# A change to a kernel

A Trainium2 kernel in Tile. Each change is traced through the code before it is run; then its result is given, and at the end why.

## The inputs

From the reference program:

~~~python
D_MODEL = 1024
BATCH = 1
SEQ = 256
DEPTH = 2
D_SSD = D_MODEL
SSD_HEADDIM = 64
SSD_HEADS = D_SSD // SSD_HEADDIM
SSD_GROUPS = 4
HEADS_PER_GROUP = SSD_HEADS // SSD_GROUPS
SSD_STATE = 128
CHUNK = 128
CONV_WIDTH = 3
CONV_XBC = D_SSD + 2 * SSD_GROUPS * SSD_STATE
D_SC = D_MODEL
SC_GROUPS = 16
D_MIX = D_SSD + D_SC
D_FF = ((8 * D_MODEL // 3 + 255) // 256) * 256
RMS_EPS = 1e-5
DT_MIN = 1e-3
DT_MAX = 1e-1
IN_COLS = D_SSD + CONV_XBC + 2 * SSD_HEADS + 3 * D_SC
SPLIT_POINTS = (D_SSD,
                D_SSD + CONV_XBC,
                D_SSD + CONV_XBC + SSD_HEADS,
                D_SSD + CONV_XBC + 2 * SSD_HEADS,
                D_SSD + CONV_XBC + 2 * SSD_HEADS + D_SC,
                D_SSD + CONV_XBC + 2 * SSD_HEADS + 2 * D_SC)
kernel_name = 'bidir_hybrid_ssd_shortconv_convffn'
_first_inputs = setup_inputs
_narrow_inputs = setup_inputs
~~~

The reference program's inputs, by name, type and shape:

~~~text
x: float32 [1, 256, 1024]
w_in: float32 [2, 1024, 6176]
conv_xbc_w: float32 [2, 3, 2048]
conv_xbc_b: float32 [2, 2048]
dt_bias_f: float32 [2, 16]
dt_bias_b: float32 [2, 16]
a_log_f: float32 [2, 16]
a_log_b: float32 [2, 16]
d_skip: float32 [2, 16]
ssd_norm_w: float32 [2, 1024]
sc_conv_w: float32 [2, 3, 1024]
w_out: float32 [2, 2048, 1024]
norm1_w: float32 [2, 1024]
norm2_w: float32 [2, 1024]
w_ffn_up: float32 [2, 1024, 5632]
ffn_conv_w: float32 [2, 3, 5632]
ffn_conv_b: float32 [2, 5632]
w_ffn_down: float32 [2, 2816, 1024]
final_norm_w: float32 [1024]
~~~

## The kernel

This version passes the check below.

~~~python
import itertools
from contextlib import ExitStack
import numpy as np
import concourse.bass as bass
import concourse.tile as tile
from concourse import mybir
from concourse._compat import with_exitstack
F32 = mybir.dt.float32
F32R = mybir.dt.float32r
AF = mybir.ActivationFunctionType
ALU = mybir.AluOpType
PSUM = bass.MemoryType.PSUM
P = 128
L = 256
D = 1024
DEPTH = 2
HEADS = 16
GROUPS = 4
HPG = HEADS // GROUPS
D_FF = 2816
NFF = D_FF // P
EPS = 1e-5
KD = D // P
KC = 4
_PARTS = [("n1", 8), ("cw", 48), ("cb", 16), ("dsk", 8), ("gn", 8), ("sw", 24), ("n2", 8),
          ("fw", 132), ("fb", 44), ("fin", 8)]
COL, NPAR = {}, 0
for _n, _c in _PARTS:
    COL[_n] = NPAR
    NPAR += _c
TRIPLES = [(t, i) for i in range(4) for t in ("c", "v", "b")]
SILUS = [("B", 0), ("z", 0), ("B", 1), ("z", 1), ("C", 0), ("z", 2), ("C", 1), ("z", 3)] + [("x", i) for i in range(4)]
IN_ORDER = SILUS + TRIPLES
IN_BASE = {"z": 0, "x": 1024, "B": 2048, "C": 2560, "b": 3104, "c": 4128, "v": 5152}
DT_BASE = 3072
_STARTS = (1, 3, 3, 7, 9, 11, 11, 15, 17, 19, 19, 21, 21, 23, 24, 24)
HEADS_AT = {_n: _STARTS.count(_n) for _n in _STARTS}
HEAD_LAG = 4
NORM_LAG = 4
ROWS_AHEAD = 2
STAGES_AT = (3, 5, 7, 9)
SPLIT_FROM = 7
NORMS = {"n1": D, "n2": D, "fin": D, "gn": 2 * P}
NU = 4
LNEXP, SILU = "natural_log_exp_and_others", "silu_and_others"
AHEAD = 4
WARM = 12
LAG = 6
TAIL = 4
@with_exitstack
def hybrid_trunk(ctx: ExitStack, tc: tile.TileContext, xT, w_in, w_dt, w_out, w_up, w_dn, w_dnt,
                 par, hpar, ident_d, masks_d, out):
    nc = tc.nc
    const = ctx.enter_context(tc.tile_pool(name="const", bufs=1))
    wp = ctx.enter_context(tc.tile_pool(name="wp", bufs=4))
    act = ctx.enter_context(tc.tile_pool(name="act", bufs=28))
    kb = ctx.enter_context(tc.tile_pool(name="kb", bufs=10))
    kc2 = ctx.enter_context(tc.tile_pool(name="kc2", bufs=8))
    tmp = ctx.enter_context(tc.tile_pool(name="tmp", bufs=2))
    one = ctx.enter_context(tc.tile_pool(name="one", bufs=1))
    dram = ctx.enter_context(tc.tile_pool(name="dram", bufs=2, space=bass.MemoryType.DRAM))
    ps_mm = ctx.enter_context(tc.tile_pool(name="ps_mm", bufs=4, space=PSUM))
    ps_g = ctx.enter_context(tc.tile_pool(name="ps_g", bufs=4, space=PSUM))
    v, s = nc.vector, nc.scalar
    class te:
        last = None
        @classmethod
        def put(cls, i):
            if cls.last is not None:
                after(i, cls.last)
            cls.last = i
        @classmethod
        def matmul(cls, *args, **kw):
            cls.put(nc.tensor.matmul(*args, **kw))
        @classmethod
        def transpose(cls, *args):
            cls.put(nc.tensor.transpose(*args))
    def hilo(full, hi, lo):
        s.copy(hi, full)
        v.tensor_tensor(out=lo, in0=full, in1=hi.bitcast(F32), op=ALU.subtract)
    plan = []
    for l in range(DEPTH):
        ins = [(w_in[l, i, c], KC, 256) for i in range(len(IN_ORDER)) for c in range(2)]
        plan += ins[:1] + [(w_dt[l], KD, 32)] + ins[1:]
        plan += [(w_out[l, p, c], KC, 256) for p, c in OUT_ORDER]
        for kind, i in FFN_ORDER:
            plan += [(w_up[l, i, c], KC, 256) for c in range(2)] if kind == "up" else [(w_dn[l, i], 1, 1024)]
        plan += [(w_dnt[l, p], TAIL, 256) for p in range(4)]
    split = []
    pos = [0]
    tab = {"load": None, "uses": []}
    def after(a, b):
        tc.add_manual_dep(a.ins, b.ins.name,
                          mybir.DependencyInfo(mybir.DependencyClass.NoSync, mybir.DependencyReason.DATA),
                          reason="order on the engine")
    def table(name):
        load = s.preload_act_table_set(name)
        for i in tab["uses"] or [x for x in [tab["load"]] if x is not None]:
            after(load, i)
        tab["load"], tab["uses"] = load, []
    def lut(*args, **kw):
        i = s.activation(*args, **kw)
        after(i, tab["load"])
        tab["uses"].append(i)
    def issue(halves=1, between=lambda: None):
        src, kc, cols = plan[len(split)]
        n = kc * cols
        raw = wp.tile([P, KC * 256], F32, name="raw")
        wh = wp.tile([P, KC * 256], F32R, name="wh", bufs=7)
        if cols == 32:
            nc.sync.dma_start(out=raw[:, :n], in_=src)
            r3 = raw[:, :n].rearrange("p (k c) -> p k c", k=kc)
            w4 = wh[:, :2 * n].rearrange("p (k i c) -> p k i c", k=kc, i=2)
            hilo(r3, w4[:, :, 0, :], w4[:, :, 1, :])
            split.append((wh, None, kc, cols))
            return
        wl = wp.tile([P, KC * 256], F32R, name="wl", bufs=7)
        for i in range(halves):
            o = slice(i * n // halves, (i + 1) * n // halves)
            nc.sync.dma_start(out=raw[:, o], in_=src[:, o])
            hilo(raw[:, o], wh[:, o], wl[:, o])
            if i == 0:
                between()
        split.append((wh, wl, kc, cols))
    def chunk():
        while len(split) < min(len(plan), pos[0] + 1 + AHEAD):
            issue()
        got = split[pos[0]]
        split[pos[0]] = None
        pos[0] += 1
        return got
    def k1(name, dt=F32):
        t = kb.tile([P, L], dt, name=name, tag="k1")
        return t
    def k2(name, dt=F32):
        t = kc2.tile([P, 2, L], dt, name=name, tag="k2")
        return t
    def parts(name, dt=F32R):
        t = act.tile([P, 2, L], dt, name=name, tag="act")
        return t
    def bank(name):
        t = ps_g.tile([P, 2, L], F32, name=name, tag="g")
        return t
    table(LNEXP)
    h = [const.tile([P, 2, L], F32, name=f"h{p}") for p in range(4)]
    pars = [const.tile([P, NPAR], F32, name=f"pars{l}") for l in range(DEPTH)]
    wn = [const.tile([P, len(NORMS), 8], F32, name=f"wn{l}") for l in range(DEPTH)]
    ones = const.tile([P, P], F32, name="ones")
    v.memset(ones, 1.0)
    def load(p):
        nc.sync.dma_start(out=h[p], in_=xT[:, 2 * p:2 * p + 2, :])
    s.dma_start(out=pars[0][:, 0:8], in_=par[0, :, 0:8])
    load(0)
    issue(2, lambda: load(1))
    load(2)
    load(3)
    issue()
    issue(2)
    s.dma_start(out=pars[0][:, 8:], in_=par[0, :, 8:])
    warm = bank("warm")
    for _ in range(WARM):
        te.matmul(warm[:, 0, 0:P], ones, ones, start=True, stop=True)
    eps = const.tile([P, 1], F32, name="eps")
    v.memset(eps, EPS)
    hp = const.tile([64, 2 * DEPTH], F32, name="hp")
    nc.gpsimd.dma_start(out=hp, in_=hpar)
    ident = const.tile([P, P], F32, name="ident")
    masks = const.tile([P, 2, P], F32, name="masks")
    ea = const.tile([64, DEPTH], F32, name="ea")
    def constants():
        nc.gpsimd.dma_start(out=ident, in_=ident_d)
        nc.gpsimd.dma_start(out=masks, in_=masks_d)
        for l in range(1, DEPTH):
            nc.gpsimd.dma_start(out=pars[l], in_=par[l])
        lut(ea, hp[:, DEPTH:2 * DEPTH], AF.Exp)
    def scaled(l):
        for i, (name, n) in enumerate(NORMS.items()):
            a = s.activation(wn[l][:, i], pars[l][:, COL[name]:COL[name] + 8], AF.Identity, scale=-0.5 / n)
            if l:
                after(a, tab["uses"][-1])
    def wc(l, name, j):
        return wn[l][:, list(NORMS).index(name), j:j + 1]
    def pc(l, name, j):
        return pars[l][:, COL[name] + j:COL[name] + j + 1]
    def products(ps, wts, xs, first, last, js=None):
        wh, wl, kc, cols = wts
        for kk in range(kc):
            xh, xl = xs[kk]
            for j in js or range(cols // P):
                o = kk * cols + j * P
                a, b = wh[:, o:o + P], wl[:, o:o + P]
                f = first and kk == 0
                e = last and kk == kc - 1
                te.matmul(ps[:, j, :], a, xh, start=f and j == 0, stop=False, skip_group_check=True)
                te.matmul(ps[:, j, :], a, xl, start=False, stop=False, skip_group_check=True)
                te.matmul(ps[:, j, :], b, xh, start=False, stop=e, skip_group_check=True)
    def pair(xs, extra=None):
        ps = ps_mm.tile([P, 2, L], F32, name="mm")
        n = len(xs)
        for k in range(0, n, KC):
            products(ps, chunk(), xs[k:k + KC], k == 0, k + KC >= n)
            if extra is not None:
                extra(k)
        return ps
    def squares(p, src, acc):
        sq = k2("sq")
        s.activation(sq, src, AF.Square)
        if p == 0:
            return sq
        r = k2("sqa")
        v.tensor_tensor(out=r, in0=acc, in1=sq, op=ALU.add)
        return r
    def halves_sum(sq):
        r = k1("sqh")
        v.tensor_tensor(out=r, in0=sq[:, 0, :], in1=sq[:, 1, :], op=ALU.add)
        return r
    def rstd(sq, n, name, sq_on):
        tot = bank(name)[:, 0, :]
        te.matmul(tot, ones, sq, start=True, stop=True)
        r = tmp.tile([P, L], F32, name="rs1") if name == "tot" else k1("grs")
        return newton(tot, n, k1("ry"), k1("rt"), r, sq_on)
    def newton(tot, n, y, t, r, sq_on=s):
        lut(y, tot, AF.Ln, scale=1.0 / n, bias=eps)
        lut(y, y, AF.Exp, scale=-0.5)
        if sq_on is v:
            v.tensor_tensor(out=t, in0=y, in1=y, op=ALU.mult)
        else:
            s.activation(t, y, AF.Square)
        v.scalar_tensor_tensor(out=t, in0=tot, scalar=n * EPS, in1=t, op0=ALU.add, op1=ALU.mult)
        v.scalar_tensor_tensor(out=r, in0=t, scalar=-3.0 * n, in1=y, op0=ALU.add, op1=ALU.mult)
        return r
    def weighted(l, name):
        xs = []
        for p in range(4):
            hi, lo = parts("hwh"), parts("hwl")
            for j in range(2):
                w = pc(l, name, 2 * p + j)
                s.activation(hi[:, j, :], h[p][:, j, :], AF.Identity, scale=w)
                v.scalar_tensor_tensor(out=lo[:, j, :], in0=h[p][:, j, :], scalar=w,
                                       in1=hi[:, j, :].bitcast(F32), op0=ALU.mult, op1=ALU.subtract)
                xs.append((hi[:, j, :], lo[:, j, :]))
        return xs
    def normed(l, name, r):
        xs = []
        for p in range(4):
            hi, lo, n = parts("nh"), parts("nl"), k2("nf")
            for j in range(2):
                v.scalar_tensor_tensor(out=n[:, j, :], in0=h[p][:, j, :], scalar=wc(l, name, 2 * p + j),
                                       in1=r, op0=ALU.mult, op1=ALU.mult)
            hilo(n, hi, lo)
            xs += [(hi[:, j, :], lo[:, j, :]) for j in range(2)]
        return xs
    def both(r):
        return bass.AP(r.tensor, r.offset, [r.ap[0], [0, 2], r.ap[1]])
    class Norm:
        def __init__(self, l, name):
            self.l, self.name = l, name
            self.raw = weighted(l, name)
            self.sq = None
            for p in range(4):
                self.sq = squares(p, h[p], self.sq)
        def scale(self):
            if self.l == 0 and self.name == "n1":
                scaled(0)
            self.r = rstd(halves_sum(self.sq), D, "tot", v)
            self.full = normed(self.l, self.name, self.r)
        def whole(self):
            return pair(self.full)
        def take(self, ps, early):
            if not early:
                return [ps[:, 0, :], ps[:, 1, :]]
            u = k2("u")
            v.scalar_tensor_tensor(out=u, in0=ps, scalar=-0.5 / D, in1=both(self.r), op0=ALU.mult, op1=ALU.mult)
            return [u[:, 0, :], u[:, 1, :]]
        def pairs(self, extra=None):
            ps = [pair(self.raw, extra), pair(self.raw, lambda k: self.scale() if k == 0 else None)]
            for x in ps:
                yield self.take(x, True)
            for n in itertools.count(2):
                yield self.take(pair(self.raw if n < NU else self.full), n < NU)
    def conv(u, w0, w1, w2):
        acc = k1("cacc")
        s.activation(acc, u, AF.Identity, scale=w1)
        v.scalar_tensor_tensor(out=acc[:, 1:L], in0=u[:, 0:L - 1], scalar=w0, in1=acc[:, 1:L],
                               op0=ALU.mult, op1=ALU.add)
        v.scalar_tensor_tensor(out=acc[:, 0:L - 1], in0=u[:, 1:L], scalar=w2, in1=acc[:, 0:L - 1],
                               op0=ALU.mult, op1=ALU.add)
        return acc
    def taps(l, name, j, n):
        return [pc(l, name, i * n + j) for i in range(3)]
    def discretise(l, nm):
        ps = bank("dtp")
        wh = None
        def dots(k0):
            nonlocal wh
            if wh is None:
                wh = chunk()[0]
            for k in range(k0, k0 + KC):
                xh, xl = nm.raw[k]
                te.matmul(ps[0:64, 0, :], wh[:, k * 64:k * 64 + 64], xh, start=k == 0, stop=False, skip_group_check=True)
                te.matmul(ps[0:32, 0, :], wh[:, k * 64:k * 64 + 32], xl, start=False, stop=k == KD - 1,
                          skip_group_check=True)
        yield dots
        def row(name, dt=F32):
            return k1(name, dt)[0:64, 0:P]
        vv, q, z, z2, rl, a, cs = [row(n) for n in ("dv", "dq", "dz", "dz2", "drl", "da", "dcs")]
        rows = [one.tile([P, P], F32, name=f"rows{i}") for i in range(2)]
        blk = [slice(c * P, (c + 1) * P) for c in range(2)]
        qd = [slice(c * 32, (c + 1) * 32) for c in range(4)]
        src = k1("dsum")[0:32, :]
        s.copy(src, ps[32:64, 0, :])
        v.tensor_tensor(out=src, in0=src, in1=ps[0:32, 0, :], op=ALU.add)
        for c in range(2):
            v.scalar_tensor_tensor(out=vv[qd[c], :], in0=src[:, blk[c]], scalar=-0.5 / D, in1=nm.r[0:32, blk[c]],
                                   op0=ALU.mult, op1=ALU.mult)
        s.activation(q, vv, AF.Abs, bias=hp[:, l:l + 1])
        s.activation(rl, vv, AF.Relu, bias=hp[:, l:l + 1])
        lut(q, q, AF.Exp, scale=-1.0)
        yield
        v.tensor_scalar(out=z2, in0=q, scalar1=2.0, scalar2=None, op0=ALU.add)
        v.reciprocal(out=z, in_=z2)
        v.tensor_tensor(out=z, in0=z, in1=q, op=ALU.mult)
        v.tensor_tensor(out=z2, in0=z, in1=z, op=ALU.mult)
        yield
        v.tensor_scalar(out=q, in0=z2, scalar1=2.0 / 15, scalar2=None, op0=ALU.mult)
        for i in (13, 11, 9, 7, 5, 3):
            v.scalar_tensor_tensor(out=q, in0=q, scalar=2.0 / i, in1=z2, op0=ALU.add, op1=ALU.mult)
        v.scalar_tensor_tensor(out=q, in0=q, scalar=2.0, in1=z, op0=ALU.add, op1=ALU.mult)
        yield
        dt, rs = rows[0][0:64, :], row("drs")
        v.tensor_tensor(out=dt, in0=q, in1=rl, op=ALU.add)
        v.tensor_scalar(out=a, in0=dt, scalar1=ea[:, l:l + 1], scalar2=-1.0, op0=ALU.mult, op1=ALU.mult)
        v.tensor_tensor_scan(cs, ones[0:64, :], a, 0.0, ALU.mult, ALU.add)
        v.tensor_tensor_scan(rs[:, ::-1], ones[0:64, :], a[:, ::-1], 0.0, ALU.mult, ALU.add)
        yield
        keep = tc.keep_in_program_order
        keep(s.activation(rows[0][64:128, :], cs, AF.Identity, scale=-1.0))
        keep(s.activation(rows[1][0:64, :], rs, AF.Identity, scale=-1.0))
        keep(s.activation(rows[1][64:96, :], cs[qd[0], :], AF.Identity, scale=-1.0, bias=cs[qd[0], P - 1:P]))
        keep(s.activation(rows[1][96:128, :], rs[qd[1], :], AF.Identity, scale=-1.0, bias=rs[qd[1], 0:1]))
        dcs = dram.tile([HEADS, 2, L], F32, name="dcs")
        for c in range(2):
            for i, t in enumerate((cs, rs)):
                nc.gpsimd.dma_start(out=dcs[:, i, blk[c]], in_=t[32 * c + 16 * i:32 * c + 16 * i + 16, :])
        yield
        tp = bank("tp")[:, 0, :]
        for i in range(2):
            te.transpose(tp[:, blk[i]], rows[i], ident)
        tok = one.tile([P, L], F32, name="tok")
        s.copy(tok, tp)
        gt = one.tile([P, 2, HEADS], F32, name="gtok")
        def two(o):
            return bass.AP(tok.tensor, tok.offset + o, [tok.ap[0], [48, 2], [1, HEADS]])
        lut(gt, two(192), AF.Exp)
        v.tensor_tensor(out=gt, in0=gt, in1=two(0), op=ALU.mult)
        er = row("der")
        lut(er[qd[0], :], rs[qd[0], :], AF.Exp)
        lut(er[qd[1], :], cs[qd[1], :], AF.Exp)
        der = dram.tile([HEADS, L], F32, name="der")
        for c in range(2):
            nc.gpsimd.dma_start(out=der[:, blk[c]], in_=er[16 + 16 * c:32 + 16 * c, :])
        yield dcs, der, tok, gt
    def diag(t):
        return bass.AP(t.tensor, t.offset, [t.ap[0], [3 * P, 2], [1, P]])
    def group(l, g, xs, bt, ct, gt):
        tp = bank("xp").rearrange("p j l -> p (j l)")
        for c in range(2):
            for j in range(2):
                te.transpose(tp[:, c * L + j * P:c * L + (j + 1) * P], xs[g][:, j, c * P:(c + 1) * P], ident)
        xt = tmp.tile([P, 512], F32, name="xt")
        s.copy(xt, tp)
        sp = bank("sp").rearrange("p j l -> p (j l)")
        bb, cc = bt[g // 2][:, g % 2, :], ct[g // 2][:, g % 2, :]
        for c in range(2):
            te.matmul(sp[:, c * L:(c + 1) * L], bb[:, c * P:(c + 1) * P], cc, start=True, stop=True)
        sm = tmp.tile([P, 2, 2, P], F32, name="sm")
        so = tmp.tile([P, 2, P], F32, name="so")
        for i in range(2):
            v.tensor_tensor(out=sm[:, i], in0=diag(sp), in1=both(masks[:, i, :]), op=ALU.mult)
        s.copy(so, sp[:, P:3 * P].rearrange("p (c x) -> p c x", c=2))
        xg = tmp.tile([P, 2, HPG, 64], F32, name="xg")
        gg = gt[:, :, HPG * g:HPG * (g + 1)]
        v.tensor_tensor(out=xg, in0=xt.rearrange("p (c f x) -> p c f x", c=2, f=HPG),
                        in1=bass.AP(gg.tensor, gg.offset, list(gg.ap) + [[0, 64]]), op=ALU.mult)
        return xt, sm, so, xg
    def head(hd, bc, tok, grp):
        sm = grp[1]
        hb = HEADS + hd
        def col(c, q, hx):
            return tok[:, 64 * q + 32 * c + hx:64 * q + 32 * c + hx + 1]
        e, e2, w = [k1(n).rearrange("p (c x) -> p c x", c=2) for n in ("e", "e2", "w")]
        m = tmp.tile([P, 2, P], F32, name="m", bufs=5)
        for i, (t, hx) in enumerate(((e, hd), (e2, hb))):
            for c in range(2):
                s.activation(t[:, c, :], bc[:, i, c * P:(c + 1) * P], AF.Identity, bias=col(c, 1 + i, hx))
        v.tensor_tensor(out=e, in0=e, in1=e2, op=ALU.min)
        lut(e, e, AF.Exp)
        for c in range(2):
            s.activation(w[:, c, :], sm[:, 0, c, :], AF.Identity, scale=col(c, 0, hd))
            v.scalar_tensor_tensor(out=w[:, c, :], in0=sm[:, 1, c, :], scalar=col(c, 0, hb), in1=w[:, c, :],
                                   op0=ALU.mult, op1=ALU.add)
        v.tensor_tensor(out=m, in0=e, in1=w, op=ALU.mult)
        return m
    def head_out(hd, grp, m, py):
        xt, _, so, xg = grp
        i, f = hd % 2, hd % HPG
        for c in range(2):
            te.matmul(py[64 * i:64 * i + 64, 0, c * P:(c + 1) * P], xt[:, c * L + f * 64:c * L + (f + 1) * 64],
                      m[:, c, :], start=True, stop=True, skip_group_check=True)
        if i == 0:
            for c in range(2):
                te.matmul(py[:, 1, (1 - c) * P:(2 - c) * P], xg[:, c, f:f + 2, :].rearrange("p f x -> p (f x)"),
                          so[:, c, :], start=True, stop=True, skip_group_check=True)
    def mixer(l):
        nm = Norm(l, "n1")
        dts = discretise(l, nm)
        dots = next(dts)
        feat = {}
        us_of = nm.pairs(dots)
        for n, (t, i) in enumerate(SILUS):
            us = next(us_of)
            if n == 0:
                next(dts)
                if l == 0:
                    constants()
                table(SILU)
            dst = parts(f"{t}{i}", F32)
            for j in range(2):
                if t == "z":
                    lut(dst[:, j, :], us[j], AF.Silu)
                    continue
                ch = {"x": 0, "B": 8, "C": 12}[t] + 2 * i + j
                acc = conv(us[j], *taps(l, "cw", ch, 16))
                lut(dst[:, j, :], acc, AF.Silu, bias=pc(l, "cb", ch))
            feat[t, i] = dst
            if l == 0 and n == 3:
                scaled(1)
            if n in STAGES_AT:
                next(dts)
        table(LNEXP)
        xs = [feat["x", i] for i in range(4)]
        bt = [feat["B", i] for i in range(2)]
        ct = [feat["C", i] for i in range(2)]
        mix = [None] * 16
        state = {"hd": 0, "due": []}
        def later(slot, f):
            state["due"].append((slot, f))
        def run(slot):
            while any(x[0] <= slot for x in state["due"]):
                i = next(i for i, x in enumerate(state["due"]) if x[0] <= slot)
                state["due"].pop(i)[1](slot)
        def products_of(hd, grp, m):
            def f(slot):
                if hd % 2 == 0:
                    state["py"] = bank("py")
                py = state["py"]
                head_out(hd, grp, m, py)
                g, j = hd // HPG, (hd % HPG) // 2
                if hd % 2 == 1:
                    t = k1("yo")
                    er = state["er"].pop(0)
                    v.tensor_tensor(out=t, in0=py[:, 1, :], in1=er, op=ALU.mult)
                    v.scalar_tensor_tensor(out=xs[g][:, j, :], in0=xs[g][:, j, :], scalar=pc(l, "dsk", 2 * g + j),
                                           in1=py[:, 0, :], op0=ALU.mult, op1=ALU.add)
                    v.tensor_tensor(out=xs[g][:, j, :], in0=xs[g][:, j, :], in1=t, op=ALU.add)
                if hd % HPG == HPG - 1:
                    v.tensor_tensor(out=xs[g], in0=xs[g], in1=feat["z", g], op=ALU.mult)
                    sq = k2("sq")
                    s.activation(sq, xs[g], AF.Square)
                    v.tensor_tensor(out=sq[:, 0, :], in0=sq[:, 0, :], in1=sq[:, 1, :], op=ALU.add)
                    later(slot + NORM_LAG, lambda slot: group_norm(g, sq[:, 0, :]))
            return f
        def group_norm(g, sq):
            r = rstd(sq, 2 * P, "gt", s)
            for j in range(2):
                v.scalar_tensor_tensor(out=xs[g][:, j, :], in0=xs[g][:, j, :], scalar=wc(l, "gn", 2 * g + j), in1=r,
                                       op0=ALU.mult, op1=ALU.mult)
            state["ready"].append((2 * g, xs[g]))
        def load_rows(upto):
            while state["rows"] <= min(upto, HEADS - 1):
                hd = state["rows"]
                bc = kc2.tile([P, 2, L], F32, name="bc", tag="bc", bufs=4)
                r = dcs[hd]
                nc.gpsimd.dma_start(out=bc, in_=bass.AP(r.tensor, r.offset, [[0, P]] + list(r.ap)))
                state["bc"].append(bc)
                if hd % 2:
                    e = kb.tile([P, L], F32, name="er", tag="er", bufs=3)
                    r = der[hd - 1:hd + 1]
                    nc.gpsimd.dma_start(out=e, in_=bass.AP(r.tensor, r.offset, [[L, 2], [0, 64], [1, L]]))
                    state["er"].append(e)
                state["rows"] += 1
        def heads(slot):
            for _ in range(HEADS_AT.get(slot, 0)):
                hd = state["hd"]
                load_rows(hd + ROWS_AHEAD)
                if hd % HPG == 0:
                    state["grp"] = group(l, hd // HPG, xs, bt, ct, gtok)
                state["hd"] += 1
                later(slot + HEAD_LAG, products_of(hd, state["grp"], head(hd, state["bc"].pop(0), tok, state["grp"])))
        def split_next():
            if state["ready"]:
                k, y = state["ready"].pop(state["ready"].index(max(state["ready"], key=lambda x: (x[0] >= 8, -x[0]))))
                hi, lo = parts("mixh"), parts("mixl")
                hilo(y, hi, lo)
                for j in range(2):
                    mix[k + j] = (hi[:, j, :], lo[:, j, :])
        state.update(ready=[], rows=0, bc=[], er=[])
        cur = {}
        for n, (t, i) in enumerate(TRIPLES):
            ps = nm.whole()
            if n == 0:
                dcs, der, tok, gtok = next(dts)
                load_rows(ROWS_AHEAD)
            run(2 * n + 1)
            if t == "c":
                cur["c"] = tmp.tile([P, 2, L], F32, name="sc_c", bufs=1)
                s.copy(cur["c"], ps)
            elif t == "v":
                cv = k2("cv")
                v.tensor_tensor(out=cv, in0=ps, in1=cur["c"], op=ALU.mult)
                cur["y"] = [conv(cv[:, j, :], *taps(l, "sw", 2 * i + j, 8)) for j in range(2)]
            else:
                y = parts("sy", F32)
                for j in range(2):
                    v.tensor_tensor(out=y[:, j, :], in0=ps[:, j, :], in1=cur["y"][j], op=ALU.mult)
                state["ready"].append((8 + 2 * i, y))
            heads(2 * n + 1)
            if n >= SPLIT_FROM:
                split_next()
        open_ps = {}
        for n, (p, c) in enumerate(OUT_ORDER, 2 * len(TRIPLES)):
            split_next()
            if c == 0:
                open_ps[p] = ps_mm.tile([P, 2, L], F32, name="mm")
            k0 = (8 + 4 * c) % 16
            products(open_ps[p], chunk(), mix[k0:k0 + KC], c == 0, c == 3)
            run(n)
            heads(n)
            if c == 3:
                v.tensor_tensor(out=h[p], in0=h[p], in1=open_ps[p], op=ALU.add)
    def ffn(l):
        us_of = Norm(l, "n2").pairs()
        acts, acc = [], []
        for kind, i in FFN_ORDER:
            if kind == "down":
                if i == 0:
                    acc = [bank("dn") for _ in range(4)]
                wh, wl, _, _ = chunk()
                for p in range(4):
                    products(acc[p], (wh[:, p * 256:], wl[:, p * 256:], 1, 256), acts[i:i + 1], i == 0, False)
                continue
            us = next(us_of)
            if i == 0:
                table(SILU)
            g = conv(us[0], *taps(l, "fw", i, 2 * NFF))
            u = conv(us[1], *taps(l, "fw", NFF + i, 2 * NFF))
            sg = k1("sg")
            lut(sg, g, AF.Silu, bias=pc(l, "fb", i))
            if i % 2 == 0:
                hi, lo, a = parts("acth"), parts("actl"), k2("af")
            v.scalar_tensor_tensor(out=a[:, i % 2, :], in0=u, scalar=pc(l, "fb", NFF + i), in1=sg,
                                   op0=ALU.add, op1=ALU.mult)
            if i % 2 == 1:
                hilo(a, hi, lo)
                acts += [(hi[:, j, :], lo[:, j, :]) for j in range(2)]
        for p in range(4):
            wts = chunk()
            if l < DEPTH - 1 or p < 3:
                products(acc[p], wts, acts[NFF - TAIL:], False, True)
                v.tensor_tensor(out=h[p], in0=h[p], in1=acc[p], op=ALU.add)
            if l < DEPTH - 1:
                continue
            o = parts("o", F32)
            final["hw"].append(o)
            if p < 3:
                final["sq"] = squares(p, h[p], final.get("sq"))
                for j in range(2):
                    s.activation(o[:, j, :], h[p][:, j, :], AF.Identity, scale=wc(0, "fin", 2 * p + j))
                continue
            final["sqs"] = [halves_sum(final["sq"])]
            for j in range(2):
                products(acc[p], wts, acts[NFF - TAIL:], False, True, (j,))
                if j == 0:
                    for q in range(3):
                        turned(q)
                v.tensor_tensor(out=h[p][:, j, :], in0=h[p][:, j, :], in1=acc[p][:, j, :], op=ALU.add)
                sq = k1("sqj")
                s.activation(sq, h[p][:, j, :], AF.Square)
                final["sqs"].append(sq)
                v.tensor_scalar(out=o[:, j, :], in0=h[p][:, j, :], scalar1=wc(0, "fin", 2 * p + j), scalar2=None,
                                op0=ALU.mult)
        table(LNEXP)
    final = {"turn": [], "hw": []}
    def turned(p):
        if p % 2 == 0:
            final["turn"] += [ps_mm.tile([P, 2, L], F32, name="mm") for _ in range(2)]
        for j in range(2):
            for c in range(2):
                t = final["turn"][2 * (p // 2) + c]
                te.transpose(t[:, p % 2, j * P:(j + 1) * P], final["hw"][p][:, j, c * P:(c + 1) * P], ident)
    for l in range(DEPTH):
        mixer(l)
        ffn(l)
    tot = bank("tot")[:, 0, 0:2]
    sqs = final["sqs"]
    for j, sq in enumerate(sqs):
        for c in range(2):
            te.matmul(tot[:, c:c + 1], sq[:, c * P:(c + 1) * P], ones[:, 0:1],
                      start=j == 0 and c == 0, stop=j == len(sqs) - 1, skip_group_check=True)
    turned(3)
    r = newton(tot, D, *[one.tile([P, 2], F32, name=n) for n in ("gry", "grt", "grs")])
    for i in range(2):
        for c in range(2):
            t = final["turn"][2 * i + c]
            o = parts("fo", F32)
            if c == 0:
                s.activation(o, t, AF.Identity, scale=r[:, c:c + 1])
            else:
                v.tensor_scalar(out=o, in0=t, scalar1=r[:, c:c + 1], scalar2=None, op0=ALU.mult)
            (nc.sync if c else s).dma_start(out=out[c * P:(c + 1) * P, i * 512:(i + 1) * 512],
                                            in_=o.rearrange("p j l -> p (j l)"))
OUT_ORDER = [(p, c) for c in range(4) for p in range(4)]
FFN_ORDER = []
for _i in range(NFF):
    FFN_ORDER += [("up", _i)] + ([("down", _i - LAG)] if 0 <= _i - LAG < NFF - TAIL else [])
FFN_ORDER += [("down", _i) for _i in range(NFF - LAG, NFF - TAIL)]
def _pairs(w, kt):
    k, c = w.shape
    return w.reshape(kt, P, c // 256, 256).transpose(2, 1, 0, 3).reshape(c // 256, P, kt * 256)
def _chunks(w, kt):
    k, c = w.shape
    return w.reshape(kt // KC, KC, P, c // 256, 256).transpose(3, 0, 2, 1, 4).reshape(c // 256, kt // KC, P, KC * 256)
def _feat(a):
    return a.reshape(-1, P).T
def kernel(**inputs):
    import concourse.bacc as _bacc
    from concourse.bass_utils import run_bass_kernel_spmd as _run
    f = {k: np.asarray(a) for k, a in inputs.items()}
    x = f["x"][0]
    arrays = {"xT": x.T.reshape(KD, P, L).transpose(1, 0, 2)}
    w_in = f["w_in"]
    arrays["w_in"] = np.stack([
        np.concatenate([_chunks(w_in[l, :, IN_BASE[t] + 256 * i:IN_BASE[t] + 256 * (i + 1)], KD) for t, i in IN_ORDER])
        for l in range(DEPTH)])
    arrays["w_dt"] = w_in[:, :, DT_BASE:DT_BASE + 32].reshape(DEPTH, KD, P, 32).transpose(0, 2, 1, 3).reshape(DEPTH, P, KD * 32)
    w_out = f["w_out"]
    arrays["w_out"] = np.stack([
        _chunks(np.concatenate([w_out[l, D:], w_out[l, :D]]), 2 * KD) for l in range(DEPTH)])
    w_up = f["w_ffn_up"]
    arrays["w_up"] = np.stack([
        _chunks(w_up[l].reshape(D, 2, NFF, P).transpose(0, 2, 1, 3).reshape(D, 2 * D_FF), KD) for l in range(DEPTH)])
    w_dn = f["w_ffn_down"].reshape(DEPTH, NFF, P, D)
    arrays["w_dn"] = w_dn[:, :NFF - TAIL]
    arrays["w_dnt"] = np.stack([_pairs(w_dn[l, NFF - TAIL:].reshape(TAIL * P, D), TAIL) for l in range(DEPTH)])
    par = []
    for l in range(DEPTH):
        par.append(np.concatenate([
            _feat(f["norm1_w"][l]), _feat(f["conv_xbc_w"][l]), _feat(f["conv_xbc_b"][l]),
            _feat(np.repeat(f["d_skip"][l], 64)), _feat(f["ssd_norm_w"][l]), _feat(f["sc_conv_w"][l]),
            _feat(f["norm2_w"][l]), _feat(f["ffn_conv_w"][l]), _feat(f["ffn_conv_b"][l]),
            _feat(f["final_norm_w"])], axis=1))
    arrays["par"] = np.stack(par)
    arrays["hpar"] = np.stack(
        [np.concatenate([f["dt_bias_f"][l], f["dt_bias_b"][l]] * 2) for l in range(DEPTH)]
        + [np.concatenate([f["a_log_f"][l], f["a_log_b"][l]] * 2) for l in range(DEPTH)], axis=1)
    arrays["ident"] = np.eye(P, dtype=np.float32)
    up = np.triu(np.ones((P, P), np.float32))
    arrays["masks"] = np.stack([up, up.T], axis=1)
    nc = _bacc.Bacc("TRN2", target_bir_lowering=False, num_devices=1)
    feeds, args = {}, []
    for name, a in arrays.items():
        a = np.ascontiguousarray(a)
        feeds[f"in_{name}_dram"] = a
        args.append(nc.dram_tensor(f"in_{name}_dram", a.shape, mybir.dt.from_np(a.dtype), kind="ExternalInput").ap())
    args.append(nc.dram_tensor("out_0_dram", (L, D), F32, kind="ExternalOutput").ap())
    with tile.TileContext(nc) as tc:
        hybrid_trunk(tc, *args)
    r = _run(nc, [feeds], core_ids=[0])
    return r.results[0]["out_0_dram"][None]
~~~

## The check

Each version is built for the chip and then run in the instruction-level simulator with its race detector on. The run must end, and the outputs must be finite and agree with the reference within bounds. A version can fail by a data race, a semaphore race, a deadlock, NaN or inf, wrong values, a read of memory that it has not written, or a refusal by the build. The simulator fills memory that was never written with NaN and refuses most reads of bytes that still belong to an earlier tile. Tile gives a tile its slot at its first write; tiles of one tag take their slots in the order in which the code first writes them, while other ready work may be reordered; a deadlock over slots is found when the kernel is built.

## Change 1, to the kernel above

~~~diff
--- before.py
+++ after.py
@@ -44,6 +44,7 @@
 NU = 4
 LNEXP, SILU = "natural_log_exp_and_others", "silu_and_others"
 AHEAD = 4
+ACT1, ACT2 = 16, 12
 WARM = 12
 LAG = 6
 TAIL = 4
@@ -53,7 +54,8 @@
     nc = tc.nc
     const = ctx.enter_context(tc.tile_pool(name="const", bufs=1))
     wp = ctx.enter_context(tc.tile_pool(name="wp", bufs=4))
-    act = ctx.enter_context(tc.tile_pool(name="act", bufs=28))
+    act = ctx.enter_context(tc.tile_pool(name="act", bufs=ACT1))
+    act2 = ctx.enter_context(tc.tile_pool(name="act2", bufs=ACT2))
     kb = ctx.enter_context(tc.tile_pool(name="kb", bufs=10))
     kc2 = ctx.enter_context(tc.tile_pool(name="kc2", bufs=8))
     tmp = ctx.enter_context(tc.tile_pool(name="tmp", bufs=2))
@@ -135,9 +137,12 @@
     def k2(name, dt=F32):
         t = kc2.tile([P, 2, L], dt, name=name, tag="k2")
         return t
-    def parts(name, dt=F32R):
-        t = act.tile([P, 2, L], dt, name=name, tag="act")
+    def full(name):
+        t = act.tile([P, 2, L], F32, name=name, tag="act")
         return t
+    def split2(name):
+        t = act2.tile([P, 2, 2, L], F32R, name=name, tag="act2")
+        return t[:, 0], t[:, 1], [t[:, :, j, :] for j in range(2)]
     def bank(name):
         t = ps_g.tile([P, 2, L], F32, name=name, tag="g")
         return t
@@ -182,18 +187,18 @@
         return wn[l][:, list(NORMS).index(name), j:j + 1]
     def pc(l, name, j):
         return pars[l][:, COL[name] + j:COL[name] + j + 1]
+    def both(r):
+        return bass.AP(r.tensor, r.offset, [r.ap[0], [0, 2], r.ap[1]])
     def products(ps, wts, xs, first, last, js=None):
         wh, wl, kc, cols = wts
         for kk in range(kc):
-            xh, xl = xs[kk]
+            x = xs[kk]
             for j in js or range(cols // P):
                 o = kk * cols + j * P
-                a, b = wh[:, o:o + P], wl[:, o:o + P]
                 f = first and kk == 0
                 e = last and kk == kc - 1
-                te.matmul(ps[:, j, :], a, xh, start=f and j == 0, stop=False, skip_group_check=True)
-                te.matmul(ps[:, j, :], a, xl, start=False, stop=False, skip_group_check=True)
-                te.matmul(ps[:, j, :], b, xh, start=False, stop=e, skip_group_check=True)
+                te.matmul(ps[:, j, :], wl[:, o:o + P], x[:, 0, :], start=f and j == 0, stop=False, skip_group_check=True)
+                te.matmul(both(ps[:, j, :]), wh[:, o:o + P], x, start=False, stop=e, skip_group_check=True)
     def pair(xs, extra=None):
         ps = ps_mm.tile([P, 2, L], F32, name="mm")
         n = len(xs)
@@ -232,26 +237,24 @@
     def weighted(l, name):
         xs = []
         for p in range(4):
-            hi, lo = parts("hwh"), parts("hwl")
+            hi, lo, both_parts = split2("hw")
             for j in range(2):
                 w = pc(l, name, 2 * p + j)
                 s.activation(hi[:, j, :], h[p][:, j, :], AF.Identity, scale=w)
                 v.scalar_tensor_tensor(out=lo[:, j, :], in0=h[p][:, j, :], scalar=w,
                                        in1=hi[:, j, :].bitcast(F32), op0=ALU.mult, op1=ALU.subtract)
-                xs.append((hi[:, j, :], lo[:, j, :]))
+            xs += both_parts
         return xs
     def normed(l, name, r):
         xs = []
         for p in range(4):
-            hi, lo, n = parts("nh"), parts("nl"), k2("nf")
+            (hi, lo, both_parts), n = split2("nh"), k2("nf")
             for j in range(2):
                 v.scalar_tensor_tensor(out=n[:, j, :], in0=h[p][:, j, :], scalar=wc(l, name, 2 * p + j),
                                        in1=r, op0=ALU.mult, op1=ALU.mult)
             hilo(n, hi, lo)
-            xs += [(hi[:, j, :], lo[:, j, :]) for j in range(2)]
+            xs += both_parts
         return xs
-    def both(r):
-        return bass.AP(r.tensor, r.offset, [r.ap[0], [0, 2], r.ap[1]])
     class Norm:
         def __init__(self, l, name):
             self.l, self.name = l, name
@@ -296,7 +299,7 @@
             if wh is None:
                 wh = chunk()[0]
             for k in range(k0, k0 + KC):
-                xh, xl = nm.raw[k]
+                xh, xl = nm.raw[k][:, 0, :], nm.raw[k][:, 1, :]
                 te.matmul(ps[0:64, 0, :], wh[:, k * 64:k * 64 + 64], xh, start=k == 0, stop=False, skip_group_check=True)
                 te.matmul(ps[0:32, 0, :], wh[:, k * 64:k * 64 + 32], xl, start=False, stop=k == KD - 1,
                           skip_group_check=True)
@@ -424,7 +427,7 @@
                 if l == 0:
                     constants()
                 table(SILU)
-            dst = parts(f"{t}{i}", F32)
+            dst = full(f"{t}{i}")
             for j in range(2):
                 if t == "z":
                     lut(dst[:, j, :], us[j], AF.Silu)
@@ -500,10 +503,8 @@
         def split_next():
             if state["ready"]:
                 k, y = state["ready"].pop(state["ready"].index(max(state["ready"], key=lambda x: (x[0] >= 8, -x[0]))))
-                hi, lo = parts("mixh"), parts("mixl")
+                hi, lo, mix[k:k + 2] = split2("mixp")
                 hilo(y, hi, lo)
-                for j in range(2):
-                    mix[k + j] = (hi[:, j, :], lo[:, j, :])
         state.update(ready=[], rows=0, bc=[], er=[])
         cur = {}
         for n, (t, i) in enumerate(TRIPLES):
@@ -520,7 +521,7 @@
                 v.tensor_tensor(out=cv, in0=ps, in1=cur["c"], op=ALU.mult)
                 cur["y"] = [conv(cv[:, j, :], *taps(l, "sw", 2 * i + j, 8)) for j in range(2)]
             else:
-                y = parts("sy", F32)
+                y = full("sy")
                 for j in range(2):
                     v.tensor_tensor(out=y[:, j, :], in0=ps[:, j, :], in1=cur["y"][j], op=ALU.mult)
                 state["ready"].append((8 + 2 * i, y))
@@ -557,12 +558,12 @@
             sg = k1("sg")
             lut(sg, g, AF.Silu, bias=pc(l, "fb", i))
             if i % 2 == 0:
-                hi, lo, a = parts("acth"), parts("actl"), k2("af")
+                (hi, lo, both_parts), a = split2("actp"), k2("af")
             v.scalar_tensor_tensor(out=a[:, i % 2, :], in0=u, scalar=pc(l, "fb", NFF + i), in1=sg,
                                    op0=ALU.add, op1=ALU.mult)
             if i % 2 == 1:
                 hilo(a, hi, lo)
-                acts += [(hi[:, j, :], lo[:, j, :]) for j in range(2)]
+                acts += both_parts
         for p in range(4):
             wts = chunk()
             if l < DEPTH - 1 or p < 3:
@@ -570,7 +571,7 @@
                 v.tensor_tensor(out=h[p], in0=h[p], in1=acc[p], op=ALU.add)
             if l < DEPTH - 1:
                 continue
-            o = parts("o", F32)
+            o = full("o")
             final["hw"].append(o)
             if p < 3:
                 final["sq"] = squares(p, h[p], final.get("sq"))
@@ -612,7 +613,7 @@
     for i in range(2):
         for c in range(2):
             t = final["turn"][2 * i + c]
-            o = parts("fo", F32)
+            o = full("fo")
             if c == 0:
                 s.activation(o, t, AF.Identity, scale=r[:, c:c + 1])
             else:
~~~

### Trace

1. The hunks in order.
 - Constants: `ACT1, ACT2 = 16, 12` are added.
 - Pools: `act` goes from 28 to 16 slots, and a new SBUF pool `act2` has 12 slots.
 - Helpers: `parts` becomes `full` (F32, tag "act") and `split2` (F32R `[P, 2, 2, L]`, tag "act2"). `split2` returns the high plane, the low plane and one `[P, 2, L]` view per j.
 - `both` moves above `products`.
 - `products`: three matmuls become two. The second streams 512 columns into `both(ps[:, j, :])`, whose outer step is 0.
 - `weighted`, `normed`, `split_next` and the FFN's `acts` store views instead of (hi, lo) tuples.
 - `discretise` indexes the view for xh and xl.
 - The `dst`, `sy`, `o` and `fo` tiles come from `full`.

2. Names. Is any `parts` call left over? The removed calls are `hwh/hwl`, `nh/nl`, `dst`, `mixh/mixl`, `sy`, `acth/actl`, `o` and `fo`, and each has a replacement. `hilo(full, hi, lo)` has a parameter called `full`, which is local to `hilo`; that function never calls the new helper. `both_parts` does not hide `both`. In `split_next`, `hi, lo, mix[k:k + 2] = split2("mixp")` assigns a two-element list to a two-element slice, so `mix` keeps 16 entries. Names resolve.

3. Shape of the views. `t[:, 0]` is `[P, 2, L]`, the high plane for j = 0 and 1, and `t[:, 1]` is the low plane. `t[:, :, j, :]` is `[P, 2, L]` with outer step 512 elements and inner step 1: index 0 is xh of half j, index 1 is xl. `hilo(n, hi, lo)` therefore writes exactly what the views read. In `discretise`, `nm.raw[k][:, 0, :]` and `[:, 1, :]` are xh and xl as before. The index mapping is consistent.

4. Accumulation order in `products`. With first and kk = 0: at j = 0 the plain matmul wl·xh has `start=True`. It clears the bits of the whole 2 KiB bank and writes columns 0–255, setting their bits. The next matmul sends xh and then xl onto those same columns with `start=False`, so both passes should add. At j = 1, wl·xh has `start=False` on clear bits, so it overwrites columns 256–511 and sets them, and the second matmul adds. A middle trip (kk = 2) only adds. The last has `stop=e`, which the Trainium skill says has no observable effect.

5. Does one matmul that names each output column twice sum both passes? The products are wh·xh and wh·xl, and the needed sum is wl·xh + wh·xh + wh·xl. The skill's PSUM page describes accumulation element by element where the bit is set, but does not say what happens when one instruction repeats an address. The two visits lie 256 columns apart. The moving operand has 512 columns, at the stated limit, and the output bytes stay inside one bank. This remains a residual risk for values or a builder rule, and the printed lines do not settle it.

6. Slots of tag "act" (16). In a mixer, `SILUS` makes 12 `full` tiles, all kept in `feat`; four `sy` tiles bring the total to 16. The last layer's FFN uses four `o` and then four `fo`, by which time the mixer tiles are dead. Each demand fits the count.

7. Slots of tag "act2" (12). `weighted` writes 4 and `normed` writes 4, giving 8 live. `split_next` begins at n = 7 of `TRIPLES`, while `nm.full` is still read through n = 11; the raw tiles are dead after the fourth SILU pair. Eight mix tiles beside four normed tiles give 12. In the FFN, `actp` tiles wait about LAG = 6 steps, or about 3 pairs, beside raw and full; the tail keeps two more. No count here points to a certain cycle.

8. Space. The slot count stays 16 + 12 = 28, but are the slots still the same size? An old `act` slot was 2 × 256 × 4 = 2048 bytes, so 28 slots took 57,344 bytes. An `act2` slot is 2 × 2 × 256 × 4 = 4096 bytes. The pools now take 16 × 2048 + 12 × 4096 = 32,768 + 49,152 = 81,920 bytes, a growth of 24,576 per partition. The whole sum is needed.

9. Bytes per partition, tag by tag.
 - `wp`: raw 4 × 4096, wh 7 × 4096, wl 7 × 4096 = 73,728.
 - `kb`: k1 10 × 1024 and er 3 × 1024 = 13,312.
 - `kc2`: k2 8 × 2048 and bc 4 × 2048 = 24,576.
 - `tmp`: rs1 2 × 1024, xt 2 × 2048, sm 2 × 2048, so 2 × 1024, xg 2 × 2048, m 5 × 1024, sc_c 1 × 2048 = 23,552.
 - `one`: two rows tiles at 512, tok 1024, gtok 128, three tiny ones: about 2,200.
 - `const`: four h at 2048 = 8192; two pars at 304 × 4 = 1216, so 2432; two wn at 128 = 256; ones 512, ident 512, masks 1024; eps, hp and ea are tiny: about 13,000.

 These come to about 150,400 without the activation pools.

10. Totals. Before: 150,400 + 57,344 ≈ 207,700 bytes. After: 150,400 + 81,920 ≈ 232,300 bytes. The skill's SBUF page gives 224 KiB active per partition on trn2 (229,376 bytes) and about 208 KiB usable (212,992 bytes) once the descriptor scratch is reserved. The version before fits with roughly 5 KB to spare, in agreement with its passing. The version after is about 19 KB over the usable size, and about 3 KB over even the full active size.

11. Can anything shrink that sum? Each tag reserves its `bufs` slots at the size of its largest tile. Every pool is entered through `ctx.enter_context`, so all are open together to the end of the kernel. `wp`, `kb`, `kc2`, `tmp`, `one` and `const` are not reduced in the diff. Dropping `const` and `one` entirely would still leave 217,088 bytes, above 212,992. Small errors in padding or tiny tiles cannot change the answer.

12. Weighing. The lack of space is met at the build, before any schedule or value matters, and holds on every schedule. The repeated output address in `both(ps[:, j, :])` would only count afterwards. The forecast is a refusal by the build for lack of SBUF: the split into two pools kept the count of 28 slots while 12 of them doubled in size.

Verdict before the run: the build refuses it (chance of passing: 4 in 100).

### Result

The version was refused by the build.

~~~text
AssertionError: Matmult output 0 (mm_182): the access pattern [[512, 128], [0, 2], [1, 256]] ([step, count] pairs, steps in elements) names some elements more than once. No semaphore wait can go between two writes of one instruction, and bass does not define which of them stays (an accumulating DMA loses additions). Name each element once, or split the instruction into several, each waiting for the one before to complete.
  line 279, in pairs: ps = [pair(self.raw, extra), pair(self.raw, lambda k: self.scale() if k == 0 else None)]
  line 206, in pair: products(ps, chunk(), xs[k:k + KC], k == 0, k + KC >= n)
  line 201, in products: te.matmul(both(ps[:, j, :]), wh[:, o:o + P], x, start=False, stop=e, skip_group_check=True)
  line 76, in matmul: cls.put(nc.tensor.matmul(*args, **kw))
~~~

## Why change 1 failed

Another version passed the same check. Against the failing version (the hunks that bear on the fault; 4 others are left out):

~~~diff
--- before.py
+++ after.py
@@ -44,7 +44,7 @@
 NU = 4
 LNEXP, SILU = "natural_log_exp_and_others", "silu_and_others"
 AHEAD = 4
-ACT1, ACT2 = 16, 12
+ACT1, ACT2 = 13, 10
 WARM = 12
 LAG = 6
 TAIL = 4
@@ -56,7 +56,7 @@
     wp = ctx.enter_context(tc.tile_pool(name="wp", bufs=4))
     act = ctx.enter_context(tc.tile_pool(name="act", bufs=ACT1))
     act2 = ctx.enter_context(tc.tile_pool(name="act2", bufs=ACT2))
-    kb = ctx.enter_context(tc.tile_pool(name="kb", bufs=10))
+    kb = ctx.enter_context(tc.tile_pool(name="kb", bufs=12))
     kc2 = ctx.enter_context(tc.tile_pool(name="kc2", bufs=8))
     tmp = ctx.enter_context(tc.tile_pool(name="tmp", bufs=2))
     one = ctx.enter_context(tc.tile_pool(name="one", bufs=1))
@@ -108,7 +108,7 @@
         src, kc, cols = plan[len(split)]
         n = kc * cols
         raw = wp.tile([P, KC * 256], F32, name="raw")
-        wh = wp.tile([P, KC * 256], F32R, name="wh", bufs=7)
+        wh = wp.tile([P, KC * 256], F32R, name="wh", bufs=6)
         if cols == 32:
             nc.sync.dma_start(out=raw[:, :n], in_=src)
             r3 = raw[:, :n].rearrange("p (k c) -> p k c", k=kc)
@@ -116,7 +116,7 @@
             hilo(r3, w4[:, :, 0, :], w4[:, :, 1, :])
             split.append((wh, None, kc, cols))
             return
-        wl = wp.tile([P, KC * 256], F32R, name="wl", bufs=7)
+        wl = wp.tile([P, KC * 256], F32R, name="wl", bufs=6)
         for i in range(halves):
             o = slice(i * n // halves, (i + 1) * n // halves)
             nc.sync.dma_start(out=raw[:, o], in_=src[:, o])
@@ -197,8 +197,29 @@
                 o = kk * cols + j * P
                 f = first and kk == 0
                 e = last and kk == kc - 1
-                te.matmul(ps[:, j, :], wl[:, o:o + P], x[:, 0, :], start=f and j == 0, stop=False, skip_group_check=True)
-                te.matmul(both(ps[:, j, :]), wh[:, o:o + P], x, start=False, stop=e, skip_group_check=True)
+                te.matmul(ps[:, j, :], wh[:, o:o + P], x[:, 0, :], start=f and j == 0, stop=False, skip_group_check=True)
+                te.matmul(ps[:, j, :], wh[:, o:o + P], x[:, 1, :], start=False, stop=False, skip_group_check=True)
+                te.matmul(ps[:, j, :], wl[:, o:o + P], x[:, 0, :], start=False, stop=e, skip_group_check=True)
+    def wide_products(ps, wts, xs, first, last):
+        wh, wl, kc, cols = wts
+        for kk in range(kc):
+            for j in range(2):
+                o = kk * cols + j * P
+                te.matmul(ps[j], wh[:, o:o + P], xs[kk], start=first and kk == 0, stop=False, skip_group_check=True)
+                te.matmul(ps[j][:, 1, :], wl[:, o:o + P], xs[kk][:, 0, :], start=False, stop=last and kk == kc - 1,
+                          skip_group_check=True)
+    def wide_pair(xs):
+        ps = [ps_mm.tile([P, 2, L], F32, name="mm") for _ in range(2)]
+        n = len(xs)
+        for k in range(0, n, KC):
+            wide_products(ps, chunk(), xs[k:k + KC], k == 0, k + KC >= n)
+        us = []
+        for j in range(2):
+            r, u = k1("mixed"), k1("us")
+            s.copy(r, ps[j][:, 1, :])
+            v.tensor_tensor(out=u, in0=ps[j][:, 0, :], in1=r, op=ALU.add)
+            us.append(u)
+        return us
     def pair(xs, extra=None):
         ps = ps_mm.tile([P, 2, L], F32, name="mm")
         n = len(xs)
~~~

The message names the cause: a matmul output whose access pattern repeats elements. In `products`, `te.matmul(both(ps[:, j, :]), wh[:, o:o + P], x, ...)` takes its output through `both`, which inserts `[0, 2]` before the row. For `ps[:, j, :]` of a `[P, 2, L]` tile that gives `[[512, 128], [0, 2], [1, 256]]`, the printed pattern. Each of 256 columns is named twice, so one instruction would write each of them twice, once for xh and once for xl. The builder's rule, stated only in the message for a matmul, refuses a matmul whose output pattern names an element twice. The DMA page states a like rule for DMA destinations. The assertion rises while `pair(self.raw, ...)` traces the matmul.

The repair's `products` sends `x[:, 0, :]` and `x[:, 1, :]` in separate matmuls onto `ps[:, j, :]`, and `wide_products` writes `ps[j]`, 512 distinct columns, whose halves are added afterwards. Each output element is named once per instruction, so the pattern is gone, not hidden. In the kernel before the change, `products` likewise used three matmuls, and `both` only fed inputs, where repeats are allowed.

On a chip. The build refuses this version, so no program exists and nothing reaches a chip.

The trace in hindsight. The forecast was right, but by a wrong cause: step 12 rested on SBUF space, while the message reports the repeated output elements. Step 5 had asked about exactly that access and left it as a "residual risk". Step 12 is false in "would only count afterwards": the assertion came while the matmul was being traced, and no space check is reported.

The space sum recounts as 150,400 + 81,920 ≈ 232,300 bytes, above 212,992; that refusal was not run. By its printed hunks, the passing version would fit: 13 × 2048 + 10 × 4096 = 67,584 for the activation pools, two more `kb` slots add 2,048, and six instead of seven `wh` and `wl` slots remove 8,192, giving about 211,800.

To carry over. When a change puts a step-0 dimension on an operand, check whether that operand is an output: the builder refuses a matmul whose output pattern names an element twice, though the repeated inputs of this kernel pass.
